# A change to a kernel

A Trainium2 kernel in Tile. Each change is traced through the code before it is run; then its result is given, and at the end why.

## The inputs

From the reference program:

~~~python
D_MODEL = 1024
BATCH = 1
SEQ = 2048
DEPTH = 1
D_INNER = 2 * D_MODEL
CONV_WIDTH = 4
EPS = 1e-6
LRU_WIDTH = D_INNER // 4
LRU_HEADS = 8
LRU_HEAD_DIM = LRU_WIDTH // LRU_HEADS
LRU_C = 8.0
HG_WIDTH = D_INNER // 4
HG_HEAD_DIM = 128
HG_HEADS = HG_WIDTH // HG_HEAD_DIM
HG_CHUNK = 64
SSD_WIDTH = D_INNER // 2
SSD_HEAD_DIM = 64
SSD_HEADS = SSD_WIDTH // SSD_HEAD_DIM
SSD_GROUPS = 2
SSD_STATE = 128
SSD_CHUNK = 128
SSD_CONV_DIM = SSD_WIDTH + 2 * SSD_GROUPS * SSD_STATE
SPLIT_SIZES = (LRU_WIDTH, LRU_WIDTH,
               HG_WIDTH, HG_WIDTH, HG_WIDTH, HG_WIDTH,
               SSD_WIDTH, SSD_CONV_DIM, SSD_HEADS)
N_IN = sum(SPLIT_SIZES)
kernel_name = "hybrid_rglru_hgrn2_ssd_parallel_heads"
_first_inputs = setup_inputs
_narrow_inputs = setup_inputs
~~~

The reference program's inputs, by name, type and shape:

~~~text
x: float32 [1, 2048, 1024]
c: float32 [1, 1024]
norm_w: float32 [1, 1024]
w_ada: float32 [1, 1024, 3072]
b_ada: float32 [1, 3072]
w_in: float32 [1, 1024, 5648]
lru_conv_w: float32 [1, 4, 512]
lru_conv_b: float32 [1, 512]
lru_wa: float32 [1, 8, 64, 64]
lru_ba: float32 [1, 8, 64]
lru_wx: float32 [1, 8, 64, 64]
lru_bx: float32 [1, 8, 64]
lru_lambda: float32 [1, 512]
hg_lb_logits: float32 [1, 512]
hg_norm_w: float32 [1, 512]
ssd_conv_w: float32 [1, 4, 1536]
ssd_conv_b: float32 [1, 1536]
ssd_dt_bias: float32 [1, 16]
ssd_a_log: float32 [1, 16]
ssd_d: float32 [1, 16]
ssd_norm_w: float32 [1, 1024]
w_out: float32 [1, 2048, 1024]
final_norm_w: float32 [1024]
~~~

## The kernel

This version passes the check below. Parts that the changes do not touch are left out, as marked.

~~~python
import itertools
from contextlib import ExitStack
import concourse.bass as bass
import concourse.tile as tile
from concourse import mybir
from concourse._compat import with_exitstack
F32 = mybir.dt.float32
F32R = mybir.dt.float32r
BF16 = mybir.dt.bfloat16
U8 = mybir.dt.uint8
AF = mybir.ActivationFunctionType
ALU = mybir.AluOpType
MUL, ADD, SUB, MAX, MIN = ALU.mult, ALU.add, ALU.subtract, ALU.max, ALU.min
PSUM = bass.MemoryType.PSUM
DRAM = bass.MemoryType.DRAM
P = 128
D = 1024
KT = D // P
T = 2048
TB = 512
NTB = T // TB
EPS = 1e-6
C_LX, C_LG, C_HQ, C_HF, C_HI, C_HG, C_SZ, C_SX, C_DT = (
    0, 512, 1024, 1536, 2048, 2560, 3072, 4096, 5632)
_COLS = {}
# ... lines 26 to 32 left out
NCOL = _n
NTMP = 32
NW = 8
PROG = ("X0 D0 w0 D1 D2 X1 S0 U8 A0 Q0 U1 C0 D3 R0 W0 A1 U1 C1 H00 H01 A2 M00 C2 w1 H02 M01 S1 M02 D4 A3 Q1 C3 R1 H03 "
        "H10 U2 W1 M03 D5 A4 M10 H11 C4 M11 H12 H04 M12 H13 M13 D6 A5 M04 H14 C5 H05 M14 D7 A6 M05 H15 C6 H06 M15 A7 M06 H16 C7 "
        "H07 B K M16 H17 E M07 M17")
LW = 4
BW = (4, 1)
L0 = 0.01
@with_exitstack
def trunk(ctx, tc, x, x_t, w_mod, w_gate, w_in, w_out, wa, wx, cols, rows, ident_in,
          tri_in, masks_in, out):
    nc = tc.nc
    V, S, G, PE = nc.vector, nc.scalar, nc.gpsimd, nc.tensor
    cpool = ctx.enter_context(tc.tile_pool(name="cpool", bufs=1))
    dpool = ctx.enter_context(tc.tile_pool(name="dpool", bufs=1, space=DRAM))
    ps_mm = ctx.enter_context(tc.tile_pool(name="ps_mm", bufs=3, space=PSUM))
    ps_sc = ctx.enter_context(tc.tile_pool(name="ps_sc", bufs=2, space=PSUM))
    ps_oy = ctx.enter_context(tc.tile_pool(name="ps_oy", bufs=1, space=PSUM))
    ps_ms = ctx.enter_context(tc.tile_pool(name="ps_ms", bufs=2, space=PSUM))
    def bank(pool, tag, name, shape=(P, TB)):
        return pool.tile(list(shape), F32, tag=tag, name=name)
    def act(o, i, f, **kw):
        S.activation(o, i, f, **kw)
    def tt(e, o, a, b, op):
        e.tensor_tensor(o, a, b, op=op)
    def stt(o, a, s, b, op0, op1):
        V.scalar_tensor_tensor(o, a, s, b, op0=op0, op1=op1)
    ident = cpool.tile([P, P], F32, name="ident")
    nc.sync.dma_start(ident, ident_in)
    col = cpool.tile([P, NCOL], F32, name="col")
    nc.sync.dma_start(col, cols)
    def cc(name, i=0, n=1):
        s = _COLS[name][0]
        return col[:, s + i:s + i + n]
    ones = cpool.tile([P, P], F32, name="ones")
    V.memset(ones, 1.0)
    tri = cpool.tile([P, P], F32, name="tri")
    maskd = cpool.tile([P, 32], F32, name="maskd")
    masks = cpool.tile([P, 5, 32], U8, name="masks")
    rowp = cpool.tile([P, 32], F32, name="rowp")
    wab = cpool.tile([P, 2, 4, P], F32, name="wab")
    gsc = cpool.tile([P, 2, 8], F32, name="gsc")
    omlb = cpool.tile([P, 2, 4], F32, name="omlb")
    cpos = cpool.tile([P, 2, 4], F32, name="cpos")
    aneg = cpool.tile([P, 16], F32, name="aneg")
    cond = cpool.tile([P, 8], F32, name="cond")
    condz = cpool.tile([P, 8, 32], F32, name="condz")
    dhalf = cpool.tile([P, 8], F32, name="dhalf")
    halo = cpool.tile([P, 16, 3], F32, name="halo")
    lcar = cpool.tile([P, 4], F32, name="lcar")
    epsc = cpool.tile([P, 3], F32, name="epsc")
    ssq = cpool.tile([P, 3, 16], F32, name="ssq")
    rstd = cpool.tile([P, 3, 16], F32, name="rstd")
    crd = [dpool.tile([16, TB], F32, name=f"crd{i}") for i in range(NTB)]
    yscr = [dpool.tile([4, P, 16, P], F32, name=f"yscr{i}") for i in range(NTB)]
    hp = ctx.enter_context(tc.tile_pool(name="hp", bufs=16))
    wp = ctx.enter_context(tc.tile_pool(name="wp", bufs=NW))
    tp = ctx.enter_context(tc.tile_pool(name="tp", bufs=2))
    ph1 = ExitStack()
    hpool = ph1.enter_context(tc.tile_pool(name="hpool", bufs=1))
    def tmp(name, shape=(P, TB), dt=F32, bufs=None):
        n = 1
        for d_ in shape[1:]:
            n *= d_
        if n * (2 if dt == BF16 else 4) >= 2048 and bufs is None:
            return tp.tile(list(shape), dt, tag="t", name=name, bufs=NTMP)
        kw = {} if bufs is None else {"bufs": bufs}
        return tp.tile(list(shape), dt, tag=name, name=name, **kw)
    def softplus(o, i, n, a_=None):
# ... lines 103 to 108 left out
        V.tensor_scalar(w, e, 2.0, None, op0=ADD)
# ... lines 110 to 113 left out
        V.tensor_scalar(p, w, ks[10], ks[9], op0=MUL, op1=ADD)
# ... lines 115 to 118 left out
        stt(o, i, 0.0, p, MAX, ADD)
    def split(hi, lo, raw, eng=G, dep=None):
        after(S.activation(hi, raw, AF.Copy), None if eng is V else dep)
        after(eng.tensor_tensor(lo, raw, hi, op=SUB), dep if eng is V else None)
    NOSYNC = mybir.DependencyInfo(mybir.DependencyClass.NoSync, mybir.DependencyReason.DATA)
    def after(ins, name):
        if name is not None:
            tc.add_manual_dep(ins.ins, name, NOSYNC, reason="slot")
    last = [None]
    def sact(o, i, f, **kw):
        d_ = S.activation(o, i, f, **kw)
        after(d_, last[0])
        last[0] = d_.ins.name
    class Blocks:
        def __init__(self):
            self.todo, self.free, self.dep = [], NW, None
        def pump(self):
            while self.todo and self.todo[0].slots <= self.free:
                b = self.todo.pop(0)
                self.free -= b.slots
                b.load(self.dep)
        def retire(self, b, name):
            self.free += b.slots
            self.dep = name
            self.pump()
    blocks = Blocks()
    wts = {}
    class OBlock:
        slots = 2
        def __init__(self, k, pool=None, tag=None, dep=None):
            self.k, self.pool, self.tag = k, pool, tag
            if pool is wp:
                blocks.todo.append(self)
            else:
                self.load(dep)
        def load(self, dep):
            k, w = self.k, []
            for hl in range(2):
                if self.pool is not None:
                    t_ = self.pool.tile([P, D], F32R, tag=self.tag, name="wo")
# ... lines 159 to 161 left out
            for nn in range(2):
                hi, lo = w[0][nn], w[1][nn]
                raw = tmp("rawo")
                d_ = nc.sync.dma_start(raw, w_out[k * P:(k + 1) * P, nn * TB:(nn + 1) * TB])
                after(d_, dep)
                if k >= 8:
                    act(hi, raw, AF.Copy, scale=cc("snw", k - 8))
                    stt(lo, raw, cc("snw", k - 8), hi, MUL, SUB)
                else:
                    split(hi, lo, raw)
            wts[k] = w
    class WBlock:
        slots = 2
        def __init__(self, c0, uses):
            self.c0, self.uses, self.raw = c0, uses, {}
            blocks.todo.append(self)
        def alloc(self):
            self.hl = [wp.tile([P, KT, P], F32R, tag="w", name="w") for _ in range(2)]
        def fetch(self, kh, dep=None):
            raw = self.raw[kh] = tmp("raw", (P, KT // 2, P))
            d_ = nc.sync.dma_start(raw, w_in[kh * 512:(kh + 1) * 512, self.c0:self.c0 + P]
                                   .rearrange("(k p) c -> p k c", p=P))
            after(d_, dep)
        def parts(self, kh, dep=None, e=G):
            ks = slice(4 * kh, 4 * kh + 4)
            split(self.hl[0][:, ks], self.hl[1][:, ks], self.raw[kh], e, dep)
        def load(self, dep):
            self.alloc()
            for kh in range(2):
                self.fetch(kh, dep)
                self.parts(kh)
        def used(self, name):
            self.uses -= 1
            if self.uses == 0:
                blocks.retire(self, name)
    class TBlock(WBlock):
        def alloc(self):
            self.hl = [Halves([None, None]), Halves([None, None])]
        def parts(self, kh, dep=None, e=G):
            hi, lo = [tmp("wt", (P, KT // 2, P), F32R) for _ in range(2)]
            self.hl[0].ts[kh], self.hl[1].ts[kh] = hi, lo
            split(hi, lo, self.raw[kh], e, dep)
        def used(self, name):
            pass
    class Halves:
        def __init__(self, ts):
            self.ts = ts
        def __getitem__(self, ix):
            return self.ts[ix[1] // 4][:, ix[1] % 4, :]
    class VBlock(WBlock):
        slots = 4
        def load(self, dep):
            p = self.c0
            self.vw = []
            rd = tmp("rawd", (P, KT, 8), bufs=1)
            d_ = nc.sync.dma_start(rd, w_in[:, C_DT + 8 * p:C_DT + 8 * p + 8].rearrange("(k p) c -> p k c", p=P))
            after(d_, dep)
            for kh in range(2):
                hi, lo = [wp.tile([P, KT // 2, 264], F32R, tag="w", name="vw") for _ in range(2)]
                for o in range(2):
                    c0 = C_HI + (2 * p + o) * P
                    raw = tmp("raw", (P, KT // 2, P))
                    d_ = nc.sync.dma_start(raw, w_in[kh * 512:(kh + 1) * 512, c0:c0 + P]
                                           .rearrange("(k p) c -> p k c", p=P))
                    after(d_, dep)
                    split(hi[:, :, o * P:(o + 1) * P], lo[:, :, o * P:(o + 1) * P], raw)
                split(hi[:, :, 256:264], lo[:, :, 256:264], rd[:, 4 * kh:4 * kh + 4])
                self.vw.append((hi, lo))
    def load_x(tb, ts=None):
        r = []
        for k in range(KT):
            t_ = ts[k // 2][:, k % 2] if ts else tmp("xt")
            nc.sync.dma_start(t_, x_t[k * P:(k + 1) * P, tb * TB:(tb + 1) * TB])
            r.append(t_)
        return r
    def rsqrt_cols(st):
        sact(st, st, AF.Sqrt, scale=1.0 / D, bias=epsc[:, 0:1])
        V.reciprocal(st, st)
        return st
    def norm_stats(tb):
        st = tmp("xst", (P, 2, 4), bufs=2)
        for n in range(2):
            for i in range(4):
                r0 = tb * TB + i * P
                xr = tmp("xr")
                nc.sync.dma_start(xr, x[r0:r0 + P, n * TB:(n + 1) * TB])
                act(xr, xr, AF.Square, accum_out=st[:, n, i:i + 1])
        tt(V, st[:, 0], st[:, 0], st[:, 1], ADD)
        return st[:, 0]
    def norm_sum(xs, sqs):
        a = sqs[0][:, 0]
        for k in range(KT):
            sq = sqs[k // 2][:, k % 2]
            act(sq, xs[k], AF.Square)
            if k > 0:
                d_ = V.tensor_tensor(a, a, sq, op=ADD)
        return a, d_.ins.name
    def norm_cols(a):
        ps = bank(ps_ms, "ms", "ps_ss")
        for i in range(4):
            PE.matmul(ps[:, i:i + 1], a[:, i * P:(i + 1) * P], ones[:, 0:1], start=True, stop=True)
        st = tmp("xsc", (P, 4), bufs=2)
        sact(st, ps[:, 0:4], AF.Sqrt, scale=1.0 / D, bias=epsc[:, 0:1])
        V.reciprocal(st, st)
        return st
    def norm_rows(st):
        ps = bank(ps_ms, "ms", "ps_rb")
        for i in range(4):
            PE.matmul(ps[:, i * P:(i + 1) * P], st[:, i:i + 1].to_broadcast([P, P]), ident, start=True, stop=True)
        rb = tmp("rb")
        act(rb, ps, AF.Copy)
        return rb
    def h_pre(xs, rb, k, dep=None):
        after(V.scalar_tensor_tensor(xs[k], xs[k], gsc[:, 1, k:k + 1], rb, op0=MUL, op1=MUL), dep)
    def h_tile(xs, k, dep=None):
        ht = hp.tile([P, 2, TB], F32R, tag="h", name="ht")
        d_ = S.activation(ht[:, 0], xs[k], AF.Identity, bias=gsc[:, 0, k:k + 1])
        after(d_, dep)
        e_ = V.scalar_tensor_tensor(ht[:, 1], xs[k], gsc[:, 0, k:k + 1], ht[:, 0], op0=ADD, op1=SUB)
        return ht, d_.ins.name, e_.ins.name
    PASSES = ((0, 0), (0, 1), (1, 0))
    def proj_mm(ps, b, ht, k):
        for n, (wl, hl) in enumerate(PASSES):
            d_ = PE.matmul(ps, b.hl[wl][:, k, :], ht[:, hl, :], start=(k == 0 and n == 0),
                           stop=(k == KT - 1 and n == 2))
        return d_.ins.name
    def v_mm(ps, b, ht, k, c):
        for n, (hl, wl) in enumerate(PASSES):
            d_ = PE.matmul(ps[:, 0:264], ht[:, hl, c * P:(c + 1) * P], b.vw[k // 4][wl][:, k % 4, :],
                           start=(k == 0 and n == 0), stop=(k == KT - 1 and n == 2))
        return d_.ins.name
    h_use = {}
    def p_proj(b, hts, name, done):
        st = {}
        def piece(k):
            if k == 0:
                st["ps"] = bank(ps_mm, "mm", name)
            u = proj_mm(st["ps"], b, hts[k], k)
            h_use[id(hts[k])] = u
            if k == KT - 1:
                done(st["ps"])
                b.used(u)
        return [lambda k=k: piece(k) for k in range(KT)]
    def p_v(b, hts, v, dtr, p):
        st = {}
        def piece(c, k0):
            if k0 == 0:
                st["ps"] = bank(ps_mm, "mm", "ps_v")
            for k in (k0, k0 + 1):
                u = v_mm(st["ps"], b, hts[k], k, c)
            if k0 == KT - 2:
                v_out(st["ps"], v, dtr, p, c)
                b.used(u)
        return [lambda c=c, k=k: piece(c, k) for c in range(4) for k in range(0, KT, 2)]
    def v_out(ps, v, dtr, p, c):
        act(v[0][:, c], ps[:, 0:P], AF.Copy)
        act(v[1][:, c], ps[:, P:2 * P], AF.Copy)
        act(dtr[:, c, 8 * p:8 * p + 8], ps[:, 256:264], AF.Copy)
    def weave(pieces, branches):
        n = sum(c for _, c in branches)
# ... lines 322 to 335 left out
    VBL, WBL = [], []
# ... lines 337 to 339 left out
    V.tensor_copy(condz[:, :, 0:1], cond.unsqueeze(2))
    for half in range(2):
        for p in range(2):
            if half == 0 and p == 0:
                WBL += [WBlock(C_HF, 2), WBlock(C_HQ, 2), TBlock(C_HG, 2)]
                blocks.todo.clear()
                blocks.free -= 4
            VBL.append(VBlock(p, 8))
            for h in (2 * p, 2 * p + 1):
                for c0 in (C_HF, C_HQ, C_HG):
                    if half == 1 or h > 0:
                        WBL.append(WBlock(c0 + h * P, 2))
        for g in range(2):
# ... lines 353 to 363 left out
    def mod_dma(j):
        mws[j] = []
        for q in range(4):
            wt = tmp("wta", (P, 2, 2 * P))
            nc.sync.dma_start(wt, w_mod[j, :, q * TB:(q + 1) * TB].rearrange("p (k c) -> p k c", k=2))
            mws[j].append(wt)
    def mod_mm(j):
        psm = bank(ps_ms, "ms", "psm")
        for k in range(KT):
            r = k % 4
            PE.matmul(psm[32 * r:32 * r + 32, 0:2 * P], condz[:, k, :], mws[j][k // 2][:, k % 2],
                      start=k < 4, stop=k >= 4)
        mas[j] = tmp("macc")
        act(mas[j][:, 0:2 * P], psm[:, 0:2 * P], AF.Copy)
    def mod_col(j):
        ma = mas.pop(j)
        psm = bank(ps_ms, "ms", "psm")
        for i in range(2):
            PE.matmul(psm[:, i:i + 1], ma[:, i * P:(i + 1) * P], ones[:, 0:1], start=True, stop=True)
        stt(gsc[:, 1, j:j + 1], psm[:, 1:2], 1.0, cc("b_scale", j), ADD, ADD)
        tt(V, gsc[:, 1, j:j + 1], gsc[:, 1, j:j + 1], cc("norm_w", j), MUL)
        tt(V, gsc[:, 0, j:j + 1], psm[:, 0:1], cc("b_shift", j), ADD)
    G.memset(wab, 0.0)
    G.memset(halo, 0.0)
    G.memset(lcar, 0.0)
    tc_pe = tc.manual_schedule(engines={mybir.EngineType.PE})
    tc_pe.__enter__()
    def consts(dep):
        mf = tmp("mf", (P, 6, 32), bufs=1)
        for d_, s_ in ((mf, masks_in), (tri, tri_in)):
            after(nc.sync.dma_start(d_, s_), dep)
        for gi, wsrc in ((0, wa), (1, wx)):
            for hh in range(2):
                after(nc.sync.dma_start(wab[hh * 64:(hh + 1) * 64, gi, :, hh * 64:(hh + 1) * 64],
                                        wsrc.rearrange("(t two) i j -> two i t j", two=2)[hh]), dep)
        V.tensor_copy(maskd, mf[:, 0])
        V.tensor_copy(masks, mf[:, 1:6])
    def early():
        nc.scalar.dma_start(rowp, rows[0:1, 0:32].to_broadcast([P, 32]))
        e4 = tmp("e4", (P, 4), bufs=1)
        p4 = tmp("p4", (P, 4), bufs=1)
        cs4 = tmp("cs4", (P, 4), bufs=1)
        tt(V, e4, cc("hlb", 0, 4), cc("hlb", 0, 4), MAX)
        tt(V, e4, cc("hlb", 0, 4), e4, SUB)
        sact(e4, e4, AF.Exp)
        V.reciprocal(p4, e4)
        tt(V, p4, e4, p4, MUL)
        V.tensor_copy(cs4, p4)
        tt(V, omlb[:, 0], cs4, p4, SUB)
        V.tensor_scalar(omlb[:, 1], omlb[:, 0], -1.0, 1.0, op0=MUL, op1=ADD)
        V.tensor_scalar(e4, cc("lam", 0, 4), -1.0, None, op0=MUL)
        softplus(cpos[:, 1], e4, 4, sact)
        V.tensor_scalar(cpos[:, 1], cpos[:, 1], 8.0, None, op0=MUL)
        V.tensor_scalar(cpos[:, 0], cpos[:, 1], -1.0, None, op0=MUL)
        sact(aneg, rowp[:, 16:32], AF.Exp)
        V.tensor_scalar(aneg, aneg, -1.0, None, op0=MUL)
        V.tensor_scalar(dhalf, cc("sd", 0, 8), 0.5, None, op0=MUL)
    early()
    sact(epsc[:, 2:3], cond[:, 0:1], AF.Square)
    sact(epsc[:, 2:3], epsc[:, 2:3], AF.Sqrt)
    hst, sst = [], []
    for h in range(4):
        st = hpool.tile([P, P], F32, name=f"hst{h}")
        hst.append(st)
    for j in range(8):
        sst.append(hpool.tile([P, P], F32, name=f"sst{j}"))
    ssb = hpool.tile([P, 8, P], F32, name="ssb")
    G.memset(ssb, 0.0)
    def conv(ps, wi, wname, bname, i):
        raw = tmp("craw", (P, TB + 3))
        act(raw[:, 0:3], halo[:, wi, :], AF.Copy)
        act(raw[:, 3:], ps, AF.Copy)
        a = tmp("cacc")
        act(a, ps, AF.Identity, scale=cc(wname, 4 * i + 3), bias=cc(bname, i))
        act(halo[:, wi, :], ps[:, TB - 3:TB], AF.Copy)
        for k in range(3):
            stt(a, raw[:, k:k + TB], cc(wname, 4 * i + k), a, MUL, ADD)
        return a, raw[:, 0:TB]
    def put_y(tb, kt, y):
        nc.scalar.dma_start(yscr[tb][:, :, kt, :].rearrange("t p n -> p t n"),
                          y.rearrange("p (t n) -> p t n", n=P))
    def stats(accs, fam, tbs):
        yield
        pq = bank(ps_ms, "ms", "pq")
        for n, tb in enumerate(tbs):
            for i in range(4):
                for r in range(4):
                    o = i * P + 32 * r
                    PE.matmul(pq[32 * r:32 * r + 32, 4 * n + i:4 * n + i + 1], accs[tb][:, o:o + 32], ones[:, 0:1],
                              start=True, stop=True)
        act(ssq[:, fam, 4 * tbs[0]:4 * tbs[0] + 8], pq[:, 0:8], AF.Copy)
        yield
    evac = [None]
    def hg_f(ps_f, h):
        f = tmp("hg_f")
        K = tmp("hg_k")
        after(S.activation(f, ps_f, AF.Sigmoid), evac[0])
        act(K, ps_f, AF.Sigmoid, scale=-1.0)
        V.tensor_scalar(f, f, omlb[:, 1, h:h + 1], omlb[:, 0, h:h + 1], op0=MUL, op1=ADD)
        return f, K
    def hg_q(ps_q, f, h):
        QQ = tmp("hg_q", (P, 2, TB), bufs=4)
        q = QQ[:, 0]
        after(S.activation(q, ps_q, AF.Sigmoid), evac[0])
        stt(q, q, omlb[:, 1, h:h + 1], ps_q, MUL, MUL)
        tt(G, QQ[:, 1], q, f, MUL)
        return QQ
    def hg_g(ps_g, h):
        gs = tmp("hg_g")
        after(S.activation(gs, ps_g, AF.Sigmoid), evac[0])
        stt(gs, gs, cc("hnw", h), ps_g, MUL, MUL)
        return gs
    def hgrn(h, tbs, fq, vs, acc, first):
        Fs, Ks, QQs, GS = ([fq[tb][n] for tb in tbs] for n in range(4))
        Qs = [q[:, 1] for q in QQs]
        Tm = list(Fs)
        sq = tmp("hg_sq", (P, 8, 32), bufs=1)
        B8 = (P, 8, 32)
        def blocks32(out, mv, rs=range(4), w=32, sh=0, ks=None):
            for n in range(2):
                for c in range(4):
                    for r in rs:
                        o = c * P + 32 * r
                        PE.matmul(out(n, c, r), (ks or Ks)[n][:, o:o + 32], mv[n][..., o + sh:o + sh + 32],
                                  start=True, stop=True)
        def at(bk, slot):
            return lambda n, c, r: bk[32 * r:32 * r + 32, slot, 4 * n + c]
        def pick(li, src):
            V.copy_predicated(sq, masks[:, li, :].unsqueeze(1).to_broadcast(B8), src)
        def level(li, outs=None):
            m = 1 << li
            nb = TB // (2 * m)
            for n in range(2):
                def two(t):
                    return t.rearrange("p (b two m) -> p b two m", two=2, m=m)
# ... lines 499 to 504 left out
                if outs:
                    act(Qo[:, :, 0, :], Qv[:, :, 0, :], AF.Copy)
                    act(Ko[:, :, 1, :], Kv[:, :, 1, :], AF.Copy)
                    Qs[n], Ks[n] = outs[n]
                Tn = tmp(f"hg_t{li}", (P, nb), bufs=2)
# ... lines 510 to 512 left out
        for li in (0, 1, 3, 5, 6):
            if li == 0:
                b0 = bank(ps_sc, "sc", "ps_sA", (P, 2, 8, 32))
                blocks32(at(b0, slice(0, 2)), QQs)
            elif li == 1:
                Qa, Ka = list(Qs), list(Ks)
                level(1, [(QQs[n][:, 0], Fs[n]) for n in range(2)])
# ... lines 520 to 523 left out
                pick(0, b0[:, 1])
            elif li == 3:
                Qa, Ka = list(Qs), list(Ks)
                level(3, [(Q1[n], K0[n]) for n in range(2)])
# ... lines 528 to 531 left out
                pick(2, b1[:, 1])
            elif li == 5:
                b3 = bank(ps_sc, "sc", "ps_sB", (P, 2, 8, 32))
                blocks32(at(b3, 0), Qs, (0, 2), 32, 32)
# ... lines 536 to 540 left out
                for r in (0, 2):
                    act(ssb[32 * r:32 * r + 32, :, 32 * r + 32:32 * r + 64], b3[32 * r:32 * r + 32, 0], AF.Copy)
            else:
                pC = bank(ps_ms, "ms", "ps_sC", (P, 8, 64))
                for c in range(4):
                    for n in range(2):
# ... lines 547 to 549 left out
                for n in range(2):
                    act(ssb[0:64, 4 * n:4 * n + 4, 64:P], pC[64 * n:64 * n + 64, 0:4], AF.Copy)
            yield LW if li > 1 else 2 * LW
            level({0: 0, 1: 2, 3: 4}.get(li, li))
        kts = []
        for n in range(2):
            pk = bank(ps_ms, "ms", "ps_kt", (P, 4, P))
            for c in range(4):
                PE.transpose(pk[:, c], Ks[n][:, c * P:(c + 1) * P], ident)
            kt = tmp("hg_kt", (P, 4, P))
            act(kt, pk, AF.Copy)
            kts.append(kt)
        yield 2
        pkvs = []
        for n, tb in enumerate(tbs):
            pkv = bank(ps_ms, "ms", "ps_kv", (P, 4, P))
            for c in range(4):
                PE.matmul(pkv[:, c], kts[n][:, c], vs[tb][:, c], start=True, stop=True)
# ... lines 568 to 570 left out
        for n, tb in enumerate(tbs):
            v, gs, f, pkv = vs[tb], GS[n], Fs[n], pkvs[n]
            pool, tag = ((ps_oy, "oy"), (ps_sc, "sc"))[n]
            po = bank(pool, tag, "ps_o", (P, 4, P))
            for c in range(4):
                ci = 4 * tb + c
                PE.matmul(po[:, c], v[:, c], ssb[:, 4 * n + c], start=True, stop=ci == 0)
                if ci == 0:
                    V.tensor_copy(st, pkv[:, c])
                else:
                    PE.matmul(po[:, c], st, Qs[n][:, c * P:(c + 1) * P], start=False, stop=True)
                    if ci < 4 * NTB - 1:
                        stt(st, st, Tm[n][:, c:c + 1], pkv[:, c], MUL, ADD)
                if c < 3:
# ... lines 585 to 594 left out
    HGW = 7 * LW + 12
    def ssd_bc(g, tb, B2, C2, da, r):
        pt = bank(ps_ms, "ms", "ps_bt", (P, 4, P))
        for c in range(4):
            PE.transpose(pt[:, c], B2[:, c * P:(c + 1) * P], ident)
        bt = tmp("s_btok", (P, 4, P))
        act(bt, pt, AF.Copy)
        yield
        pg = bank(ps_ms, "ms", "ps_g", (P, 4, P))
        for c in range(4):
            PE.matmul(pg[:, c], B2[:, c * P:(c + 1) * P], C2[:, c * P:(c + 1) * P], start=True, stop=True)
# ... lines 606 to 612 left out
    def ssd_dt(tb, dtr, r):
# ... lines 614 to 619 left out
        dc = da
        pc = bank(ps_ms, "ms", "ps_cum", (P, 2, 64))
        PE.matmul(pc[:, 0], tri, dc.rearrange("p c h -> p (c h)"), start=True, stop=True)
        PE.matmul(pc[:, 1], ones, dc.rearrange("p c h -> p (c h)"), start=True, stop=True)
# ... lines 624 to 632 left out
    def ssd_cr(tb, da):
        dag = tmp("d_g", (P, 4, P))
        G.memset(dag, 0.0)
        V.tensor_copy(dag[:, :, 0:16], da)
        pr = bank(ps_ms, "ms", "ps_cr", (P, 4, P))
        for c in range(4):
            PE.matmul(pr[:, c], dag[:, c], tri, start=True, stop=True)
        cr = tmp("d_cr")
        act(cr[0:16], pr.rearrange("p c n -> p (c n)")[0:16], AF.Copy)
        nc.sync.dma_start(crd[tb], cr[0:16])
    def ssd_cb(i, tb):
        r = []
        for hh in range(2):
            cb = tmp("s_cb")
            h_ = 2 * i + hh
            nc.sync.dma_start(cb, crd[tb][h_:h_ + 1, :].to_broadcast([P, TB]))
            r.append(cb)
        return r
    def ssd_x(i, ps_x):
        a, t = conv(ps_x, 4 + i, "scw", "scb", i)
        act(t, a, AF.Tanh, scale=0.5)
        stt(a, t, 1.0, a, ADD, MUL)
        return a
    def ssd_a(g, j, tb, x2, bcg, d, cbs, r):
# ... lines 657 to 659 left out
        cum, dtp, ew = (d[:, n].rearrange("p (c h) -> p c h", h=16) for n in range(3))
        px = bank(ps_ms, "ms", "ps_xtr", (P, 4, 2, 64))
        pxf = px.rearrange("p c h n -> p c (h n)")
        for c in range(4):
# ... lines 664 to 682 left out
    def ssd_b(g, j, tbs, xz, bcg, dts, acc, r):
# ... lines 684 to 686 left out
        for tb in tbs:
            bt, xw = bcg[tb][0], r[tb][1]
            et = dts[tb][0][:, 3].rearrange("p (c h) -> p c h", h=16)
            pkv = bank(ps_ms, "ms", "ps_bx", (P, 4, 2, 64))
            for c in range(4):
                PE.matmul(pkv[:, c].rearrange("p h n -> p (h n)"), bt[:, c],
# ... lines 693 to 695 left out
            for c in range(4):
                ci = 4 * tb + c
                if ci == 4 * NTB - 1:
                    break
                nx = sst[i] if ci == 2 * NTB - 1 else new[:, c]
                if ci == 0:
                    V.tensor_copy(nx, pkv[:, c].rearrange("p h n -> p (h n)"))
                    continue
# ... lines 704 to 709 left out
        for n, tb in enumerate(tbs):
            xdt, xw, Ms, Cs = r[tb]
            pool, tag = ((ps_oy, "oy"), (ps_ms, "ms"))[n]
            py = pys[tb] = bank(pool, tag, "ps_y", (P, 4, P))
            for c in range(4):
# ... lines 715 to 734 left out
    def ssd_z(ps_z):
        z = tmp("s_z")
        act(z, ps_z, AF.Tanh, scale=0.5)
        stt(z, z, 1.0, ps_z, ADD, MUL)
        return z
    def lru_g(ps_g):
        gs = tmp("l_gs")
        sact(gs, ps_g, AF.Sigmoid)
        tt(V, gs, gs, ps_g, MUL)
        return gs
    def lru(i, tbs, xa, gs, l0=L0):
        r, ig = {}, {}
        for n, tb in enumerate(tbs):
            pool, tag = ((ps_sc, "sc"), (ps_ms, "ms"))[n if l0 < 1 else 0]
            pr, pi = bank(pool, tag, "ps_r"), bank(pool, tag, "ps_i")
            PE.matmul(pr, wab[:, 0, i, :], xa[tb][0], start=True, stop=True)
            PE.matmul(pi, wab[:, 1, i, :], xa[tb][0], start=True, stop=True)
            r[tb] = tmp("l_r")
            sact(r[tb], pr, AF.Sigmoid, bias=cc("lba", i))
            ig[tb] = tmp("l_i")
            sact(ig[tb], pi, AF.Sigmoid, bias=cc("lbx", i))
            tt(G, ig[tb], ig[tb], xa[tb][0], MUL)
            if n == 0:
                yield l0
        yield 1
        for tb in tbs:
            a, a2 = xa[tb]
            sact(a, r[tb], AF.Exp, scale=cpos[:, 0, i:i + 1])
            sact(r[tb], r[tb], AF.Tanh, scale=cpos[:, 1, i:i + 1])
            tt(G, a2, a, a, MUL)
            stt(a2, a2, 1.0, r[tb], ADD, MUL)
            V.tensor_scalar(a2, a2, 1e-34, None, op0=MAX)
        yield 1
        for tb in tbs:
            sact(xa[tb][1], xa[tb][1], AF.Sqrt)
        for tb in tbs:
            a, a2 = xa[tb]
            tt(G, a2, a2, ig[tb], MUL)
            V.tensor_tensor_scan(r[tb], a, a2, lcar[:, i:i + 1], op0=MUL, op1=ADD)
            V.tensor_copy(lcar[:, i:i + 1], r[tb][:, TB - 1:TB])
            tt(G, gs[tb], r[tb], gs[tb], MUL)
            put_y(tb, i, gs[tb])
        yield 1
    gate = []
    def gate_calc(n):
        gt = tmp("gate")
        gate.append(gt)
        for k in range(KT):
            wt = tmp("wtg")
            nc.sync.dma_start(wt, w_gate[k * P:(k + 1) * P, n * TB:(n + 1) * TB])
            if k == 0:
                V.tensor_scalar(gt, wt, cond[:, 0:1], None, op0=MUL)
            else:
                stt(gt, wt, cond[:, k:k + 1], gt, MUL, ADD)
            if k % 2 == 1:
                yield
    def gate_rows():
        for n in range(2):
            br = tmp("br")
            nc.sync.dma_start(br, rows[0:1, 32 + D + n * TB:32 + D + (n + 1) * TB].to_broadcast([P, TB]))
            pg = bank(ps_sc, "sc", "ps_gate")
            PE.matmul(pg, ones, gate[n], start=True, stop=True)
            tt(V, gate[n], pg, br, ADD)
        yield
    def norm_gen(xs, st):
        rb = norm_rows(st)
        yield
        for k in range(KT):
            h_pre(xs, rb, k)
            if k % 4 == 3:
                yield
    def some(g, n):
        for w_ in itertools.islice(g, n):
            yield w_
    def gap(w=1):
        yield w
    def h_build(tb, xs, hts, dep):
        for k in range(KT):
            hts[k] = h_tile(xs, k, dep[k] if dep else None)[0]
            yield
    NG = 3
    six = [(ps_mm, "mm")] * 3 + [(ps_ms, "ms")] * 2 + [(ps_oy, "oy")]
    btags = six + [(ps_sc, "sc")] * 2
    bi = [0]
    tiles = list(range(T // P))
    groups = [tiles[:NG]] + [[t] for t in tiles[NG:]]
    FAMS = (1, 2, 3, 0)
    units = [(gi, f) for gi in range(len(groups)) for f in FAMS]
    yys, oos = {}, {}
    def fetch(u, lo=G):
        gi, fam = units[u]
        for t in groups[gi]:
            yr = tmp("yr", (P, 4, P))
            nc.sync.dma_start(yr, yscr[t // 4][t % 4, :, 4 * fam:4 * fam + 4, :])
            yy = [tmp("yy", (P, 4, P), F32R) for _ in range(2)]
            act(yy[0], yr, AF.Copy)
            tt(lo, yy[1], yr, yy[0], SUB)
            yys[u, t] = yy
    HTS = {}
    vit, wit = iter(VBL), iter(WBL)
    pend = []
    def run(pieces, branches=()):
        weave(pieces, list(branches))
    xs_next, xst = None, {}
    for half in range(2):
        tbs = (2 * half, 2 * half + 1)
        dtr = {tb: tmp("dtr", (P, 4, 16)) for tb in tbs}
        acc = {tb: tmp("acc") for tb in tbs}
        dts = {}
        for p in range(2):
            vb = next(vit)
            vs = {tb: [tmp("hg_v", (P, 4, P)) for _ in range(2)] for tb in tbs}
            fq = {}
            wf, wq, wg = next(wit), next(wit), next(wit)
            def d_f(h, tb):
                return lambda ps: fq.__setitem__((h, tb), hg_f(ps, h))
            def d_q(h, tb):
                return lambda ps: fq.__setitem__((h, tb), fq[h, tb] + (hg_q(ps, fq[h, tb][0], h),))
            def d_g(h, tb):
                return lambda ps: fq.__setitem__((h, tb), fq[h, tb] + (hg_g(ps, h),))
            def pv(tb):
                return p_v(vb, HTS[tb], vs[tb], dtr[tb], p)
            def pf(w, h, tb):
                return p_proj(w, HTS[tb], "ps_f", d_f(h, tb))
            def pq_(w, h, tb):
                return p_proj(w, HTS[tb], "ps_q", d_q(h, tb))
            def pg(w, h, tb):
                return p_proj(w, HTS[tb], "ps_g", d_g(h, tb))
            h = 2 * p
            if half == 0 and p == 0:
                for tb in tbs:
                    HTS[tb] = [None] * KT
                accs = {tb: [bank(ps_mm, "mm", "ps_f"), bank(ps_sc, "sc", "ps_q"),
                             bank(ps_mm, "mm", "ps_g") if tb == 0 else bank(ps_oy, "oy", "ps_g")]
                        for tb in tbs}
                xsb, sts, u_, dn, hn = {}, {}, None, None, None
                x0s = [hp.tile([P, 2, TB], F32, tag="h", name="xt") for _ in range(4)]
                sqs = [wp.tile([P, 2, TB], F32, tag="w", name="xsq") for _ in range(4)]
                los = [None, None]
                for op_ in PROG.split():
                    o_, ar = op_[0], [int(c) for c in op_[1:] if c.isdigit()]
                    if o_ == "D":
                        mod_dma(ar[0])
                    elif o_ == "A":
                        mod_mm(ar[0])
                    elif o_ == "C":
                        mod_col(ar[0])
                    elif o_ == "X":
                        xsb[ar[0]] = load_x(ar[0], x0s if ar[0] == 0 else None)
                    elif o_ == "S":
                        sts[ar[0]], dn = norm_sum(xsb[ar[0]], sqs)
                    elif o_ == "Q":
                        sts[ar[0]] = norm_cols(sts[ar[0]])
                    elif o_ == "R":
                        sts[ar[0]] = norm_rows(sts[ar[0]])
                    elif o_ == "E":
                        evac[0] = hn
                    elif o_ == "H":
                        h_pre(xsb[ar[0]], sts[ar[0]], ar[1], los[-2])
                        HTS[ar[0]][ar[1]], hn, ln = h_tile(xsb[ar[0]], ar[1])
                        los.append(ln)
                    elif o_ == "w":
                        for b_ in WBL[0:3]:
                            if ar[0] == 0:
                                b_.alloc()
                            b_.fetch(ar[0])
                    elif o_ == "W":
                        for b_ in WBL[0:3]:
                            b_.parts(ar[0], *((dn, V) if ar[0] == 0 else (hn, G)))
                    elif o_ == "U":
                        pu = bank(ps_ms, "ms", "warm", (P, 4, P))
                        for _ in range(ar[0]):
                            PE.matmul(pu, ones, ones.unsqueeze(1).to_broadcast([P, 4, P]), start=True, stop=True)
                    elif o_ == "K":
                        consts(u_)
                    elif o_ == "B":
                        blocks.dep = u_
                        blocks.pump()
                    elif o_ == "M":
                        tb, k = ar
                        for w_, ps in zip((wf, wq, wg), accs[tb]):
# ... lines 916 to 924 left out
            else:
                if p == 0:
                    g_ = pend[0][0]
                    run(pv(tbs[0]) + pf(wf, h, tbs[0]) + pq_(wq, h, tbs[0]),
                        [(some(g_, 1), L0), (norm_gen(xs_next, xst[1]), 3),
                         (h_build(tbs[1], xs_next, HTS[tbs[1]], hdep[tbs[1]]), 8), (some(g_, 9), 3)] + pend[1:])
                    run(pv(tbs[1]) + pf(wf, h, tbs[1]) + pq_(wq, h, tbs[1]) + pg(wg, h, tbs[0]) + pg(wg, h, tbs[1]))
                else:
# ... lines 933 to 936 left out
                    run(ps_, pend)
            if half == 1 or p == 1:
                first = []
            pend = [(gap(2), 2), (hgrn(h, tbs, {tb: fq[h, tb] for tb in tbs}, {tb: vs[tb][0] for tb in tbs}, acc, h == 0), HGW)]
# ... lines 941 to 952 left out
        for g in range(2):
# ... lines 954 to 963 left out
            for j in range(4):
                if half == 0 and g == 1 and j in (1, 2):
                    xst[j - 1] = norm_stats(1 + j)
                xz, ps_ = {}, []
                w = next(wit)
                for tb in tbs:
                    ps_ += p_proj(w, HTS[tb], "ps_x",
                                  lambda ps, tb=tb, xz=xz, i=4 * g + j: xz.__setitem__((0, tb), ssd_x(i, ps)))
                w = next(wit)
                for tb in tbs:
                    ps_ += p_proj(w, HTS[tb], "ps_z", lambda ps, tb=tb, xz=xz: xz.__setitem__((1, tb), ssd_z(ps)))
                run(ps_, pend)
                sr = {}
                cbs = {tb: ssd_cb(4 * g + j, tb) for tb in tbs}
                pend = [(ssd_a(g, j, tb, xz[0, tb], bcg, dts[tb][0], cbs, sr), 2) for tb in tbs]
                pend += [(gap(), 1)]
                pend += [(ssd_b(g, j, tbs, xz, bcg, dts, acc, sr), 2 * BW[0] + 2 * BW[1])]
            late = [(stats(acc, 1 + g, tbs), 2)]
        hdep = {}
        for i in range(4):
            xa, gs = {}, {}
            wx_, wg = next(wit), next(wit)
            def px(tb):
                return p_proj(wx_, HTS[tb], "ps_lx", lambda ps: xa.__setitem__(tb, conv(ps, i, "lcw", "lcb", i)))
            def pgl(tb):
                return p_proj(wg, HTS[tb], "ps_lg", lambda ps: gs.__setitem__(tb, lru_g(ps)))
            if i == 1 and half == 0:
                xst = {n: rsqrt_cols(st) for n, st in xst.items()}
            if i == 2 and half == 0:
                xs_ = load_x(2)
                pend += [(norm_gen(xs_, xst[0]), 3)]
            if i in (1, 2) and half == 1:
                pend += [(gate_calc(i - 1), 4)]
            if i < 3:
                run(px(tbs[0]) + px(tbs[1]) + pgl(tbs[0]) + pgl(tbs[1]), pend)
            else:
                run(px(tbs[0]) + pgl(tbs[0]), pend)
                hb = []
                if half == 0:
                    xs_next = load_x(3)
                    HTS[2], HTS[3] = [None] * KT, [None] * KT
                    hb = [(h_build(2, xs_, HTS[2], [h_use[id(t_)] for t_ in HTS[0]]), 8)]
                else:
                    fetch(0, V)
                    for k in (6, 7, 8, 9):
                        OBlock(k, hp, "h", h_use[id(HTS[2][2 * (k - 6) + 1])])
                run(px(tbs[1]) + pgl(tbs[1]), hb)
                for n in range(2):
                    hdep[tbs[n] + 2] = [h_use[id(t_)] for t_ in HTS[tbs[n]]]
            l0 = 5 if i == 3 and half == 1 else 2 if i == 2 and half == 0 else L0
            pend = [(lru(i, tbs, xa, gs, l0), 3 + l0)] + late
            late = []
    ph1.close()
    act(rstd[:, 0, :], ssq[:, 0, :], AF.Sqrt, scale=1.0 / 512, bias=epsc[:, 0:1])
    act(rstd[:, 1:3, :], ssq[:, 1:3, :], AF.Sqrt, scale=1.0 / 512, bias=epsc[:, 1:2])
    V.reciprocal(rstd, rstd)
    fw = [tmp("fw") for _ in range(2)]
    for n in range(2):
        nc.sync.dma_start(fw[n], rows[0:1, 32 + n * TB:32 + (n + 1) * TB].to_broadcast([P, TB]))
    op = ctx.enter_context(tc.tile_pool(name="op", bufs=2))
    def unit(u):
        gi, fam = units[u]
        grp = groups[gi]
        cyc = six if gi == 0 else btags
        pss = {}
        def mm(k4, t, n):
            if k4 == 0:
                pool, tag = cyc[bi[0] % len(cyc)]
                bi[0] += 1
                pss[t, n] = bank(pool, tag, "po")
            for i, (yl, wl) in enumerate(PASSES):
                PE.matmul(pss[t, n], yys[u, t][yl][:, k4, :], wts[4 * fam + k4][wl][n],
                          start=(k4 == 0 and i == 0), stop=(k4 == 3 and i == 2))
            if k4 < 3:
                return
            if fam == FAMS[0]:
                if t not in oos:
                    oos[t] = [tmp("o") for _ in range(2)]
            on, ps = oos[t][n], pss[t, n]
            if fam == 1:
                act(on, ps, AF.Copy, scale=rstd[:, 0, t:t + 1])
            elif fam == 0:
                tt(V, on, ps, on, ADD)
            else:
                stt(on, ps, rstd[:, fam - 1, t:t + 1], on, MUL, ADD)
        if len(grp) > 1:
            r = [lambda k4=k4, t=t, n=n: mm(k4, t, n) for k4 in range(4) for t in grp for n in range(2)]
        else:
            r = [lambda k4=k4, t=grp[0], n=n: mm(k4, t, n) for n in range(2) for k4 in range(4)]
        return r
    def finish(t):
        ss = tmp("ss", (P, 2))
        for n in range(2):
            xr = tmp("xr")
            nc.sync.dma_start(xr, x[t * P:(t + 1) * P, n * TB:(n + 1) * TB])
            o = oos[t][n]
            tt(V, o, o, gate[n], MUL)
            tt(V, o, o, xr, ADD)
            act(xr, o, AF.Square, accum_out=ss[:, n:n + 1])
        tt(V, ss[:, 0:1], ss[:, 0:1], ss[:, 1:2], ADD)
        act(ss[:, 0:1], ss[:, 0:1], AF.Sqrt, scale=1.0 / D, bias=epsc[:, 0:1])
        V.reciprocal(ss[:, 0:1], ss[:, 0:1])
        for n in range(2):
            o = oos[t][n]
            stt(o, o, ss[:, 0:1], fw[n], MUL, MUL)
            nc.gpsimd.dma_start(out[t * P:(t + 1) * P, n * TB:(n + 1) * TB], o)
    CUTS = ((0, 0, TB), (1, 0, TB // 2), (1, TB // 2, TB // 2))
    def last_unit(u):
        t, fam = tiles[-1], units[u][1]
        ss = tmp("ssl", (P, 4), bufs=1)
        of, pss = tmp("of"), {}
        for n in range(2):
            xr = tmp("xr")
            nc.sync.dma_start(xr, x[t * P:(t + 1) * P, n * TB:(n + 1) * TB])
            tt(G, oos[t][n], oos[t][n], gate[n], MUL)
            tt(G, oos[t][n], oos[t][n], xr, ADD)
        def mm(ci, k4):
            n, c0, w = CUTS[ci]
            cs = slice(c0, c0 + w)
            if k4 == 0:
                pool, tag = btags[bi[0] % len(btags)]
                bi[0] += 1
                pss[ci] = bank(pool, tag, "po")
            for i, (yl, wl) in enumerate(PASSES):
                PE.matmul(pss[ci][:, 0:w], yys[u, t][yl][:, k4, :], wts[4 * fam + k4][wl][n][:, cs],
                          start=(k4 == 0 and i == 0), stop=(k4 == 3 and i == 2))
            if k4 < 3:
                return
            o, yg = oos[t][n][:, cs], tmp("yg")
            tt(V, yg[:, 0:w], pss[ci][:, 0:w], gate[n][:, cs], MUL)
            tt(V, o, o, yg[:, 0:w], ADD)
            act(yg[:, 0:w], o, AF.Square, accum_out=ss[:, ci:ci + 1])
            if ci == 0:
                tt(G, of, o, fw[0], MUL)
            elif ci == 1:
                tt(V, ss[:, 3:4], ss[:, 0:1], ss[:, 1:2], ADD)
                V.tensor_scalar(ss[:, 3:4], ss[:, 3:4], 1.0 / D, EPS, op0=MUL, op1=ADD)
            else:
                act(ss[:, 2:3], ss[:, 2:3], AF.Sqrt, scale=1.0 / D, bias=ss[:, 3:4])
                V.reciprocal(ss[:, 2:3], ss[:, 2:3])
                act(of, of, AF.Copy, scale=ss[:, 2:3])
                stt(oos[t][1], oos[t][1], ss[:, 2:3], fw[1], MUL, MUL)
                nc.scalar.dma_start(out[t * P:(t + 1) * P, 0:TB], of)
                nc.sync.dma_start(out[t * P:(t + 1) * P, TB:D], oos[t][1])
        return [lambda ci=ci, k4=k4: mm(ci, k4) for ci in range(3) for k4 in range(4)]
    for u in range(len(units)):
        if u + 1 < len(units):
            fetch(u + 1, V if u + 1 in (4, 5) else G)
        pcs = unit(u) if u + 1 < len(units) else last_unit(u)
        if u == 0:
            weave(pcs, pend)
            for k in (12, 13, 14, 15):
                OBlock(k, hp, "h", h_use[id(HTS[3][2 * (k - 12) + 1])])
            OBlock(0, op, "wo")
        elif u == 1:
            weave(pcs, [(gate_rows(), 1)])
            OBlock(1)
            OBlock(2)
            OBlock(3)
        else:
            for f in pcs:
                f()
        if units[u][1] == FAMS[-1] and u + 1 < len(units):
            for t in groups[units[u][0]]:
                finish(t)
    tc_pe.__exit__(None, None, None)
_INS = ["x", "x_t", "w_mod", "w_gate", "w_in", "w_out", "wa", "wx", "cols", "rows", "ident", "tri", "masks"]
def _arrays(inp):
    import numpy as np
    g = {k: np.asarray(v) for k, v in inp.items()}
    def colmaj(v):
        return np.ascontiguousarray(v.reshape(-1, P).T)
    def taps(w):
        k, n = w.shape
        return w.reshape(k, n // P, P).transpose(2, 1, 0).reshape(P, -1)
    b = g["b_ada"][0]
    parts = dict(norm_w=colmaj(g["norm_w"][0]), b_shift=colmaj(b[0:D]), b_scale=colmaj(b[D:2 * D]),
                 c=colmaj(g["c"][0]), lcw=taps(g["lru_conv_w"][0]), lcb=colmaj(g["lru_conv_b"][0]),
                 lba=colmaj(g["lru_ba"][0].reshape(-1)), lbx=colmaj(g["lru_bx"][0].reshape(-1)),
                 lam=colmaj(g["lru_lambda"][0]), hlb=colmaj(g["hg_lb_logits"][0]),
                 hnw=colmaj(g["hg_norm_w"][0]), scw=taps(g["ssd_conv_w"][0]),
                 scb=colmaj(g["ssd_conv_b"][0]), snw=colmaj(g["ssd_norm_w"][0]),
                 sd=colmaj(np.repeat(g["ssd_d"][0], 64)))
    cols = np.concatenate([parts[n] for n in _COLS], axis=1)
    rows = np.concatenate([g["ssd_dt_bias"][0], g["ssd_a_log"][0], g["final_norm_w"], b[2 * D:]])[None]
    i = np.arange(P)
# ... lines 1150 to 1162 left out
def build(arrays):
    import concourse.bacc as bacc
    nc = bacc.Bacc("TRN2", target_bir_lowering=False, num_devices=1)
    args = [nc.dram_tensor(f"in_{n}", arrays[n].shape, mybir.dt.from_np(arrays[n].dtype),
                           kind="ExternalInput").ap() for n in _INS]
    out = nc.dram_tensor("out_0", (T, D), F32, kind="ExternalOutput").ap()
    with tile.TileContext(nc, schedule_with_timeline_sim=True) as tc:
        trunk(tc, *args, out)
    return nc
def kernel(**inputs):
    from concourse.bass_utils import run_bass_kernel_spmd
    arrays = _arrays(inputs)
    nc = build(arrays)
    r = run_bass_kernel_spmd(nc, [{f"in_{n}": arrays[n] for n in _INS}], core_ids=[0])
    return r.results[0]["out_0"].reshape(1, T, D)
~~~

## The check

Each version is built for the chip and then run in the instruction-level simulator with its race detector on. The run must end, and the outputs must be finite and agree with the reference within bounds. A version can fail by a data race, a semaphore race, a deadlock, NaN or inf, wrong values, a read of memory that it has not written, or a refusal by the build. The simulator fills memory that was never written with NaN and refuses most reads of bytes that still belong to an earlier tile. Tile gives a tile its slot at its first write; tiles of one tag take their slots in the order in which the code first writes them, while other ready work may be reordered; a deadlock over slots is found when the kernel is built. The race detector takes semaphore waits and drains, with what follows from them, as order. Queue order serves between TensorE's matmuls and transposes, except in the row-tile case below; on another engine it does not order a compute instruction's write after an earlier compute instruction's read, whatever the distance. It also counts as data races, when nothing orders them, two engines on one PSUM bank and 32-partition quadrant, reads included; two matmuls from different row tiles of one tiling mode into one bank and quadrant; and two Pool instructions in which different Q7 cores both read or both write the same 16 partitions, the cores being counted from each operand's start partition. A wait on an engine's compute instruction covers its earlier compute instructions. Most reads of SBUF or PSUM bytes last written under another tensor's name are refused, padding included.

## Change 1, to the kernel above

~~~diff
--- before.py
+++ after.py
@@ -435,7 +435,7 @@
         act(raw[:, 3:], ps, AF.Copy)
         a = tmp("cacc")
         act(a, ps, AF.Identity, scale=cc(wname, 4 * i + 3), bias=cc(bname, i))
-        act(halo[:, wi, :], ps[:, TB - 3:TB], AF.Copy)
+        act(halo[:, wi, :], raw[:, TB:TB + 3], AF.Copy)
         for k in range(3):
             stt(a, raw[:, k:k + TB], cc(wname, 4 * i + k), a, MUL, ADD)
         return a, raw[:, 0:TB]
@@ -813,7 +813,7 @@
             hts[k] = h_tile(xs, k, dep[k] if dep else None)[0]
             yield
     NG = 3
-    six = [(ps_mm, "mm")] * 3 + [(ps_ms, "ms")] * 2 + [(ps_oy, "oy")]
+    six = [(ps_ms, "ms")] * 2 + [(ps_oy, "oy")] + [(ps_mm, "mm")] * 3
     btags = six + [(ps_sc, "sc")] * 2
     bi = [0]
     tiles = list(range(T // P))
@@ -1010,7 +1010,7 @@
                 run(px(tbs[1]) + pgl(tbs[1]), hb)
                 for n in range(2):
                     hdep[tbs[n] + 2] = [h_use[id(t_)] for t_ in HTS[tbs[n]]]
-            l0 = 5 if i == 3 and half == 1 else 2 if i == 2 and half == 0 else L0
+            l0 = 6 if i == 3 and half == 1 else 2 if i == 2 and half == 0 else L0
             pend = [(lru(i, tbs, xa, gs, l0), 3 + l0)] + late
             late = []
     ph1.close()
@@ -1091,14 +1091,13 @@
                 return
             o, yg = oos[t][n][:, cs], tmp("yg")
             tt(V, yg[:, 0:w], pss[ci][:, 0:w], gate[n][:, cs], MUL)
-            tt(V, o, o, yg[:, 0:w], ADD)
+            d_ = V.tensor_tensor(o, o, yg[:, 0:w], op=ADD)
             act(yg[:, 0:w], o, AF.Square, accum_out=ss[:, ci:ci + 1])
-            if ci == 0:
-                tt(G, of, o, fw[0], MUL)
-            elif ci == 1:
+            if ci == 1:
                 tt(V, ss[:, 3:4], ss[:, 0:1], ss[:, 1:2], ADD)
                 V.tensor_scalar(ss[:, 3:4], ss[:, 3:4], 1.0 / D, EPS, op0=MUL, op1=ADD)
             else:
+                after(V.tensor_tensor(of, oos[t][0], fw[0], op=MUL), d_.ins.name)
                 act(ss[:, 2:3], ss[:, 2:3], AF.Sqrt, scale=1.0 / D, bias=ss[:, 3:4])
                 V.reciprocal(ss[:, 2:3], ss[:, 2:3])
                 act(of, of, AF.Copy, scale=ss[:, 2:3])
~~~

### Trace

**Step 1. The hunks.**
- H1, `conv`: the halo copy's source moves from PSUM `ps[:, TB - 3:TB]` to SBUF `raw[:, TB:TB + 3]` (tile "craw", P x 515).
- H2, `six`: the bank order becomes ms, ms, oy, mm, mm, mm. `btags` follows with sc, sc at the end.
- H3: the `l0` of the last `lru` (half 1, i 3) goes from 5 to 6, which also raises its branch weight from 8 to 9.
- H4, `last_unit`: the `tt(G, of, o, fw[0], MUL)` branch under `ci == 0` is removed. The chain becomes `if ci == 1: ... else: ...`, with a Vector multiply into `of` at the head of the `else`. It touches tiles "of", "ssl", `oos[t]` and `out`.

**Step 2. H1, indices and writer.** `act(raw[:, 3:], ps, AF.Copy)` writes columns 3..514 from `ps` 0..511. Columns 512..514 therefore hold `ps` 509..511, which is exactly `ps[:, TB - 3:TB]`. The shape is [P, 3] on both sides.

Could the halo copy read `raw` before it lands? Both are ScalarE instructions on one tile, a read after write, and Tile records that dependency and emits the semaphore.

Could a later use of `raw` destroy the tail? The function returns `raw[:, 0:TB]`, columns 0..511. `ssd_x` writes tanh there, and `lru` writes `a2` there. Neither reaches column 512.

The old halo is read by `act(raw[:, 0:3], halo[:, wi, :], AF.Copy)` before the new one is written, and that write after read is tracked as well. On the first trip halo comes from `G.memset(halo, 0.0)`. The values are the same as before.

**Step 3. H2, banks.** The tags have mm 3, sc 2, oy 1 and ms 2 buffers, 8 banks in all.

Unit 0 has three tiles and two halves, so six banks are open at `k4 == 0`: bi 0..5 takes ms, ms, oy, mm, mm, mm. Each tag is asked for exactly its buffer count, so no seventh holder is needed.

Does the woven `lru` ask for any of these while all six are open? With `l0 = 6`, `[n if l0 < 1 else 0]` selects index 0, so both of its trips use `(ps_sc, "sc")`, two banks that `six` omits. `gate_rows` in unit 1 uses sc too.

Before unit 0, ms was last used by earlier generators such as `stats`, and mm by the `lru` projections. Their evacuations are ScalarE and VectorE reads traced before unit 0's matmuls, so each slot can be released without a later matmul.

Units 0..3 consume 24 entries. Then 24 % 8 = 0 and the single tiles begin at ms, stepping through eight. An accumulation group occupies a bank of its own, so one group's `start` does not clear another's bits. No cycle appears in the printed lines.

**Step 4. H3.** `l0` is used in `yield l0`, in the branch weight and in the `l0 < 1` test. 6 and 5 give the same pool choice. Lines of `weave` are left out, so the exact interleaving cannot be read. The printed change alters only how many pieces pass between the two gate trips. On trip two the sc banks wait for the two Sigmoid reads of trip one, which come earlier in the `sact` chain. The printed lines show no dependence of those reads on later matmuls.

**Step 5. H4, which cuts reach which branch?** `CUTS` has three entries, and `mm(ci, k4)` passes the `k4 < 3` return once for each of ci = 0, 1, 2. The returned list runs ci 0 first.

Before the change, ci 0 took the first branch, ci 1 the `elif` and ci 2 the `else`. Now ci 1 takes the `if`, and both ci 0 and ci 2 take the `else`. The question is what the `else` reads on trip ci = 0.

**Step 6. Trip ci = 0 by hand.** n = 0, c0 = 0, w = 512, so `o` is `oos[t][0]` in full.
- `V.tensor_tensor(o, o, yg[:, 0:w], op=ADD)` completes the left half.
- `act(yg[:, 0:w], o, AF.Square, accum_out=ss[:, ci:ci + 1])` writes `ss[:, 0:1]`. This is the first write of the "ssl" tile.
- `V.tensor_tensor(of, oos[t][0], fw[0], op=MUL)` has written inputs, and `of` is first written here. The added dependency names an earlier instruction of the same engine, so it makes no cycle. The shapes are P x 512.
- `act(ss[:, 2:3], ss[:, 2:3], AF.Sqrt, scale=1.0 / D, bias=ss[:, 3:4])` reads columns 2 and 3.

Who wrote them? Column 2 is written only by the Square accumulation at ci = 2. Column 3 is written only by `tt(V, ss[:, 3:4], ss[:, 0:1], ss[:, 1:2], ADD)` and the following `tensor_scalar`, both at ci = 1. The code traces ci 1 and ci 2 after this Sqrt, so Tile sees their writes as writes after its read and makes them wait for it. Scheduling therefore cannot supply the values in time.

`ss = tmp("ssl", (P, 4), bufs=1)` is allocated once and has no memset. Its size is 4 elements, so the tag is "ssl" itself, with one slot and one tile. No other tile shares that tag, so both columns are unwritten when read.

**Step 7. What follows in the same trip.** The unwritten fill is NaN, so the Sqrt returns NaN into `ss[:, 2:3]`, and `V.reciprocal` keeps it. `act(of, of, AF.Copy, scale=ss[:, 2:3])` turns `of` to NaN. `stt(oos[t][1], ..., ss[:, 2:3], fw[1], MUL, MUL)` spoils the right half before its own product has been added. Two DMAs then send these rows to `out`.

**Step 8. Do the later trips repair it?** At ci = 1, `o` is `oos[t][1][:, 0:256]`, already NaN, so `ss[:, 1:2]` and then `ss[:, 3:4]` become NaN. At ci = 2 the accumulation in `ss[:, 2:3]` is NaN too. `of` is rebuilt from the sound `oos[t][0]` but scaled by NaN again. The last tile's 128 rows end as NaN even if the first read were let through.

The second pair of output DMAs writes the same DRAM rows as the first. Whether that pair is ordered need not be settled, since it comes after the unwritten read.

**Step 9. Legality.** ScalarE takes a [P, 1] bias from SBUF, and the Vector multiply has two SBUF inputs from partition 0. No new operand breaks an engine rule in the printed code. No new tile is created, so space is unchanged.

**Step 10. Weighing.** H1 keeps its values, and H2 and H3 close on bank counts. H4 sends ci 0 into the branch meant for the last cut, and its Sqrt reads `ss[:, 2:3]` and `ss[:, 3:4]` with no prior writer on any schedule. The forecast is a failure at that read of never-written memory. NaN in the output is its consequence and the nearest alternative label.

Verdict before the run: it reads memory that it has not written, or goes out of bounds (chance of passing: 2 in 100).

### Result

The version read memory that it had not written, or went out of bounds.

~~~text
RuntimeError: Attempt to read data for sbuf tensor ssl_15815 (id: 1610) accessed memory that's uninitialized
~~~

## Trying a fix

Steps 5 and 6 found it: `ssl_15815` is the `ss` tile of `last_unit`, read by the Sqrt at ci = 0 because the bare `else:` admits that cut. The repair must confine the closing branch to ci = 2; a memset would still leave wrong scaling.

~~~diff
--- before.py
+++ after.py
@@ -1097,5 +1097,5 @@
                 tt(V, ss[:, 3:4], ss[:, 0:1], ss[:, 1:2], ADD)
                 V.tensor_scalar(ss[:, 3:4], ss[:, 3:4], 1.0 / D, EPS, op0=MUL, op1=ADD)
-            else:
+            elif ci == 2:
                 after(V.tensor_tensor(of, oos[t][0], fw[0], op=MUL), d_.ins.name)
                 act(ss[:, 2:3], ss[:, 2:3], AF.Sqrt, scale=1.0 / D, bias=ss[:, 3:4])
~~~

At ci = 2 all columns of `ss` that the branch reads have writers, and `oos[t][0]` was finished at ci = 0. Each output half is again sent once. `of` takes its slot after the three `yg` tiles, each freed without needing `of`, among 32 buffers. The remaining risk is a fault that the first one hid, in the bank order or in the left-out lines of `weave` with `l0` 6; the bank counts make it small. Chance of passing: 91 in 100.

The patched version passed the check.

The run confirms the cure: the tail runs once, at the third cut, with its columns filled. The program itself changes, so the check is not merely quieted, and no order is added. Nothing of the change is given up. The halo source, the bank order and `l0 = 6` passed only together, so none is proven alone; the patched version was not run on a chip.

## Why change 1 failed

The rule is the checker's: it refuses most reads of memory that nothing has written, this Sqrt's among them. Before the change, `if ci == 0:` kept the first cut out of the tail.

A chip would suffer too (not run): ci 0 would multiply `oos[t][1]` by `fw[1]` and a meaningless scale before its product is added. That half would feed the later sums of squares, so the last tile would be wrong unless scale times `fw[1]` happened to be one.

The trace in hindsight. The forecast was right and so was its cause; steps 5 and 6 decided it, by running ci = 0 through the new branches.

Step 6 has a false sentence: "Column 2 is written only by the Square accumulation at ci = 2". The in-place Sqrt and `V.reciprocal(ss[:, 2:3], ss[:, 2:3])` write it as well, at ci 0 and again at ci 2 in the failing version; the true fact is that nothing writes it before ci 0's Sqrt reads it.

Step 3 says "ms was last used by earlier generators such as `stats`". In half 1 `stats` joins `pend` at i = 0 and is woven at i = 1. The `lru` generators of i = 0 to 2, with `l0` at `L0`, take ms on their second trip, and that of i = 2 is woven after `stats`, at i = 3. Those banks too are read out by Sigmoids traced before unit 0, so the conclusion holds.

The counts that bear on the banks hold: six from tags of 2, 1 and 3, and 24 entries over units 0 to 3. Step 4 rested partly on the left-out `weave`. Its sentence that the change "alters only how many pieces pass between the two gate trips" goes further than the printed lines: the branch weight rises from 8 to 9 and `weave` sums the weights, so the other spacings may move as well. The patched version keeps the halo source, the bank order and `l0 = 6`, and passes, which settles those doubts for the check.

To carry over. When a branch is deleted from an if/elif/else chain, list which values now fall into `else`, and for each of them name the earlier writer of everything it reads.
